# Seventh weight slot, paid for by streaming the gate rows through a two-deep ring

A Trainium2 kernel in raw Bass, reviewed for correctness before it was run.

## The reference

~~~python
import math
import jax
import jax.numpy as jnp
from jax import lax
import numpy as np
D_MODEL = 2048
BATCH = 1
SEQ = 256
DEPTH = 2
N_A_LAYERS = DEPTH // 2
N_B_LAYERS = DEPTH - N_A_LAYERS
HEAD_DIM = 128
ROT_DIM = HEAD_DIM // 4
ROPE_THETA = 500000.0
NORM_EPS = 1e-6
NEG_INF = -1e30
A_PATTERNS = ((128, 1), (512, 4), (2048, 16))
N_A_GROUPS = len(A_PATTERNS)
A_HEADS = 8
A_GROUP_WIDTH = A_HEADS * HEAD_DIM
A_QKV_WIDTH = N_A_GROUPS * 3 * A_GROUP_WIDTH
BAND_BLOCK = 128
B_HEADS = 8
B_QK_WIDTH = B_HEADS * 2 * HEAD_DIM
B_V_DIM = 2 * HEAD_DIM
B_V_WIDTH = B_HEADS * B_V_DIM
Q_BLOCK = 128
D_FF = 4 * D_MODEL
N_MOD = 6
kernel_name = "yoco_dilated_diffattn_adaln_trunk"
def rms_norm(t, gain):
    t32 = t.astype(jnp.float32)
    y = t32 * lax.rsqrt(jnp.mean(t32 * t32, axis=-1, keepdims=True) + NORM_EPS)
    return (y * gain.astype(jnp.float32)).astype(t.dtype)
def modulate(h, shift, scale):
    return h * (1.0 + scale[:, None, :]) + shift[:, None, :]
def rope_tables(positions):
    inv_freq = ROPE_THETA ** (-jnp.arange(0, ROT_DIM, 2, dtype=jnp.float32) / ROT_DIM)
    ang = positions.astype(jnp.float32)[..., None] * inv_freq
    return jnp.cos(ang)[:, :, None, :], jnp.sin(ang)[:, :, None, :]
def apply_rope(t, cos, sin):
    half = ROT_DIM // 2
    cos = cos.astype(t.dtype)
    sin = sin.astype(t.dtype)
    t1 = t[..., :half]
    t2 = t[..., half:ROT_DIM]
    return jnp.concatenate([t1 * cos - t2 * sin, t2 * cos + t1 * sin, t[..., ROT_DIM:]], axis=-1)
def rope_pairs(t, cos, sin):
    b, s, h, two, e = t.shape
    return apply_rope(t.reshape(b, s, h * two, e), cos, sin).reshape(b, s, h, two, e)
def dilated_window_attention(q, k, v, window, dilation):
    bsz, seq, heads, hd = q.shape
    sub_len = seq // dilation
    sub_win = window // dilation
    n_blk = -(-sub_len // BAND_BLOCK)
    pad = n_blk * BAND_BLOCK - sub_len
    def to_blocks(t):
        e = t.shape[-1]
        t = t.reshape(bsz, sub_len, dilation, heads, e).transpose(0, 2, 1, 3, 4)
        t = jnp.pad(t, ((0, 0), (0, 0), (0, pad), (0, 0), (0, 0)))
        return t.reshape(bsz, dilation, n_blk, BAND_BLOCK, heads, e)
    def with_prev(t):
        prev = jnp.pad(t[:, :, :-1], ((0, 0), (0, 0), (1, 0), (0, 0), (0, 0), (0, 0)))
        return jnp.concatenate([prev, t], axis=3)
    def from_blocks(t):
        e = t.shape[-1]
        t = t.reshape(bsz, dilation, n_blk * BAND_BLOCK, heads, e)[:, :, :sub_len]
        return t.transpose(0, 2, 1, 3, 4).reshape(bsz, seq, heads, e)
    qb = to_blocks(q)
    kb = with_prev(to_blocks(k))
    vb = with_prev(to_blocks(v))
    s = jnp.einsum('brnqhe,brnkhe->brnhqk', qb, kb,
                   preferred_element_type=jnp.float32) * (hd ** -0.5)
    qi = jnp.arange(BAND_BLOCK)[:, None]
    ki = jnp.arange(2 * BAND_BLOCK)[None, :]
    dist = BAND_BLOCK + qi - ki
    kpos = jnp.arange(n_blk)[:, None, None] * BAND_BLOCK - BAND_BLOCK + ki[None]
    valid = (dist >= 0) & (dist <= sub_win) & (kpos >= 0)
    s = jnp.where(valid[:, None], s, NEG_INF)
    m = jnp.max(s, axis=-1, keepdims=True)
    p = jnp.exp(s - m)
    den = jnp.sum(p, axis=-1, keepdims=True)
    o = jnp.einsum('brnhqk,brnkhe->brnqhe', p.astype(v.dtype), vb,
                   preferred_element_type=jnp.float32)
    o = o / jnp.swapaxes(den, 3, 4)
    lse = jnp.swapaxes(m + jnp.log(den), 3, 4)
    return from_blocks(o), from_blocks(lse)[..., 0]
def mixer_a(h, cos, sin, w_qkv, q_gain, k_gain, w_o):
    bsz, seq, _ = h.shape
    qkv = (h @ w_qkv).reshape(bsz, seq, N_A_GROUPS, 3, A_HEADS, HEAD_DIM)
    outs, lses = [], []
    for g, (window, dilation) in enumerate(A_PATTERNS):
        q = apply_rope(rms_norm(qkv[:, :, g, 0], q_gain[g]), cos, sin)
        k = apply_rope(rms_norm(qkv[:, :, g, 1], k_gain[g]), cos, sin)
        o, lse = dilated_window_attention(q, k, qkv[:, :, g, 2], window, dilation)
        outs.append(o)
        lses.append(lse)
    alpha = jax.nn.softmax(jnp.stack(lses), axis=0)
    o = jnp.sum(alpha[..., None] * jnp.stack(outs), axis=0)
    return o.reshape(bsz, seq, A_GROUP_WIDTH).astype(h.dtype) @ w_o
def shared_kv(x, c_act, w_ada, b_ada, g, w_k, w_v, k_gain, cos, sin):
    bsz, seq, _ = x.shape
    shift, scale = jnp.split(c_act @ w_ada + b_ada, 2, axis=-1)
    h = modulate(rms_norm(x, g), shift, scale)
    k = rms_norm((h @ w_k).reshape(bsz, seq, B_HEADS, 2, HEAD_DIM), k_gain)
    k = rope_pairs(k, cos, sin)
    v = (h @ w_v).reshape(bsz, seq, B_HEADS, B_V_DIM)
    return k, v
def differential_attention(q, k, v, lam):
    bsz, seq, heads, _, hd = q.shape
    n_blk = seq // Q_BLOCK
    qb = jnp.swapaxes(q.reshape(bsz, n_blk, Q_BLOCK, heads, 2, hd), 0, 1)
    kpos = jnp.arange(seq)
    def block(args):
        q_blk, i = args
        s = jnp.einsum('bqhce,bkhce->bhcqk', q_blk, k,
                       preferred_element_type=jnp.float32) * (hd ** -0.5)
        qpos = i * Q_BLOCK + jnp.arange(Q_BLOCK)
        s = jnp.where(kpos[None, :] <= qpos[:, None], s, NEG_INF)
        p = jax.nn.softmax(s, axis=-1)
        a = p[:, :, 0] - lam * p[:, :, 1]
        return jnp.einsum('bhqk,bkhe->bqhe', a.astype(v.dtype), v,
                          preferred_element_type=jnp.float32)
    o = lax.map(block, (qb, jnp.arange(n_blk)))
    return jnp.swapaxes(o, 0, 1).reshape(bsz, seq, heads, 2 * hd)
def mixer_b(h, k, v, cos, sin, w_q, q_gain, lam_params, subln_g, w_o, lam_init):
    bsz, seq, _ = h.shape
    q = rope_pairs(rms_norm((h @ w_q).reshape(bsz, seq, B_HEADS, 2, HEAD_DIM), q_gain), cos, sin)
    lp = lam_params.astype(jnp.float32)
    lam = jnp.exp(jnp.sum(lp[0] * lp[1])) - jnp.exp(jnp.sum(lp[2] * lp[3])) + lam_init
    o = differential_attention(q, k, v, lam)
    o = rms_norm(o, subln_g) * (1.0 - lam_init)
    return o.reshape(bsz, seq, B_V_WIDTH).astype(h.dtype) @ w_o
def sq_relu_mlp(h, w1, w2):
    return jnp.square(jax.nn.relu(h @ w1)) @ w2
def setup_inputs(seed: int = 0) -> dict:
    key = jax.random.key(seed)
    ks = jax.random.split(key, 24)
    f32 = jnp.float32
    nrm = lambda k, shape, std: jax.random.normal(k, shape, f32) * std
    ada_std = 0.5 * D_MODEL ** -0.5
    x = nrm(ks[0], (BATCH, SEQ, D_MODEL), 1.0)
    c = nrm(ks[1], (BATCH, D_MODEL), 1.0)
    positions = (jnp.arange(SEQ, dtype=jnp.int32)[None, :]
                 + jax.random.randint(ks[2], (BATCH, 1), 0, 4096, dtype=jnp.int32))
    ada_w = nrm(ks[3], (DEPTH, D_MODEL, N_MOD * D_MODEL), ada_std)
    ada_b = nrm(ks[4], (DEPTH, N_MOD * D_MODEL), 0.01)
    norm_g = 1.0 + nrm(ks[5], (DEPTH, 2, D_MODEL), 0.02)
    a_w_qkv = nrm(ks[6], (N_A_LAYERS, D_MODEL, A_QKV_WIDTH), D_MODEL ** -0.5)
    a_q_gain = 1.0 + nrm(ks[7], (N_A_LAYERS, N_A_GROUPS, HEAD_DIM), 0.02)
    a_k_gain = 1.0 + nrm(ks[8], (N_A_LAYERS, N_A_GROUPS, HEAD_DIM), 0.02)
    a_w_o = nrm(ks[9], (N_A_LAYERS, A_GROUP_WIDTH, D_MODEL), A_GROUP_WIDTH ** -0.5)
    kv_ada_w = nrm(ks[10], (D_MODEL, 2 * D_MODEL), ada_std)
    kv_ada_b = nrm(ks[11], (2 * D_MODEL,), 0.01)
    kv_norm_g = 1.0 + nrm(ks[12], (D_MODEL,), 0.02)
    kv_w_k = nrm(ks[13], (D_MODEL, B_QK_WIDTH), D_MODEL ** -0.5)
    kv_w_v = nrm(ks[14], (D_MODEL, B_V_WIDTH), D_MODEL ** -0.5)
    kv_k_gain = 1.0 + nrm(ks[15], (2, HEAD_DIM), 0.02)
    b_w_q = nrm(ks[16], (N_B_LAYERS, D_MODEL, B_QK_WIDTH), D_MODEL ** -0.5)
    b_q_gain = 1.0 + nrm(ks[17], (N_B_LAYERS, 2, HEAD_DIM), 0.02)
    b_lambda = nrm(ks[18], (N_B_LAYERS, 4, HEAD_DIM), 0.1)
    b_subln_g = 1.0 + nrm(ks[19], (N_B_LAYERS, B_V_DIM), 0.02)
    b_w_o = nrm(ks[20], (N_B_LAYERS, B_V_WIDTH, D_MODEL), B_V_WIDTH ** -0.5)
    mlp_w1 = nrm(ks[21], (DEPTH, D_MODEL, D_FF), D_MODEL ** -0.5)
    mlp_w2 = nrm(ks[22], (DEPTH, D_FF, D_MODEL), D_FF ** -0.5)
    return {"x": x, "c": c, "positions": positions, "ada_w": ada_w, "ada_b": ada_b,
            "norm_g": norm_g, "a_w_qkv": a_w_qkv, "a_q_gain": a_q_gain, "a_k_gain": a_k_gain,
            "a_w_o": a_w_o, "kv_ada_w": kv_ada_w, "kv_ada_b": kv_ada_b, "kv_norm_g": kv_norm_g,
            "kv_w_k": kv_w_k, "kv_w_v": kv_w_v, "kv_k_gain": kv_k_gain, "b_w_q": b_w_q,
            "b_q_gain": b_q_gain, "b_lambda": b_lambda, "b_subln_g": b_subln_g, "b_w_o": b_w_o,
            "mlp_w1": mlp_w1, "mlp_w2": mlp_w2}
def reference(x, c, positions, ada_w, ada_b, norm_g, a_w_qkv, a_q_gain, a_k_gain, a_w_o,
              kv_ada_w, kv_ada_b, kv_norm_g, kv_w_k, kv_w_v, kv_k_gain, b_w_q, b_q_gain,
              b_lambda, b_subln_g, b_w_o, mlp_w1, mlp_w2):
    c_act = jax.nn.silu(c)
    cos, sin = rope_tables(positions)
    k_sh = v_sh = None
    for layer in range(DEPTH):
        if layer == N_A_LAYERS:
            k_sh, v_sh = shared_kv(x, c_act, kv_ada_w, kv_ada_b, kv_norm_g, kv_w_k, kv_w_v,
                                   kv_k_gain, cos, sin)
        mod = c_act @ ada_w[layer] + ada_b[layer]
        shift_t, scale_t, gate_t, shift_m, scale_m, gate_m = jnp.split(mod, N_MOD, axis=-1)
        h = modulate(rms_norm(x, norm_g[layer, 0]), shift_t, scale_t)
        if layer < N_A_LAYERS:
            y = mixer_a(h, cos, sin, a_w_qkv[layer], a_q_gain[layer], a_k_gain[layer], a_w_o[layer])
        else:
            j = layer - N_A_LAYERS
            lam_init = 0.8 - 0.6 * math.exp(-0.3 * layer)
            y = mixer_b(h, k_sh, v_sh, cos, sin, b_w_q[j], b_q_gain[j], b_lambda[j],
                        b_subln_g[j], b_w_o[j], lam_init)
        x = x + gate_t[:, None, :] * y
        h = modulate(rms_norm(x, norm_g[layer, 1]), shift_m, scale_m)
        x = x + gate_m[:, None, :] * sq_relu_mlp(h, mlp_w1[layer], mlp_w2[layer])
    return x
_drawn_inputs = setup_inputs
def setup_inputs(seed=0):
    import zlib
    import numpy as np
    out = dict(_drawn_inputs(seed))
    spreads = {}
    factors = {'norm_g': 4.348,
     'a_q_gain': 8.0,
     'a_k_gain': 8.0,
     'kv_ada_b': 8.0,
     'kv_norm_g': 8.0,
     'kv_k_gain': 8.0,
     'b_q_gain': 8.0,
     'b_lambda': 7.625,
     'b_subln_g': 8.0}
    for name, (base, spread) in spreads.items():
        noise = np.random.default_rng([zlib.crc32(name.encode()), seed]).standard_normal(out[name].shape)
        drawn = base * np.exp(spread * noise) if base else spread * noise
        out[name] = jnp.asarray(drawn.astype(out[name].dtype))
    for name, factor in factors.items():
        out[name] = (out[name] * factor).astype(out[name].dtype)
    return out
~~~

## The kernel before

This version passed the check below.

Parts that the change does not touch are left out, as marked.

~~~python
import math
from contextlib import ExitStack
import numpy as np
import concourse.bass as bass
from concourse import mybir
P = 128
SEQ = 256
T = SEQ // P
D = 2048
KT = D // P
NC = 512
PK = 2
PIECES = KT // PK
QK = 4
SLOTS = 6
ADA_SLOTS = 2
HD = 128
HEADS_A = 8
GROUPS = 3
D_FF = 4 * D
ROT = 32
HALF = ROT // 2
EPS = 1e-6
NEG = -1e30
SCALE = float(HD) ** -0.5
LAM_INIT = 0.8 - 0.6 * math.exp(-0.3)
LAYERS = 2
MAPS = 4
V_C, V_G = 0, 1
(S_SHIFT_T0, S_SCALE_T0, S_SHIFT_M0, S_SCALE_M0, S_SHIFT_T1, S_SCALE_T1, S_SHIFT_KV, S_SCALE_KV, S_SHIFT_M1,
 S_SCALE_M1) = range(10)
GATES = 4
GATE = 10
SECTIONS = (S_SHIFT_M0, S_SCALE_M0, GATE + 0, GATE + 1, S_SHIFT_T1, S_SCALE_T1, S_SHIFT_KV, S_SCALE_KV, S_SCALE_M1,
            GATE + 2, S_SHIFT_M1, GATE + 3)
GAIN_OF = {S_SCALE_T0: 0, S_SCALE_M0: 1, S_SCALE_T1: 2, S_SCALE_KV: 4, S_SCALE_M1: 3}
def dots_until(*sections):
    return (2 + max(SECTIONS.index(x) + 1 for x in sections)) * KT
ALU = mybir.AluOpType
ACT = mybir.ActivationFunctionType
# ... lines 41 to 62 left out
FIRST_PIECES = 4
FIRST_CHUNKS = 4
FIRST_SPLIT = 3
ADA_QKV = [((g, c), j) for g, c, js in (
# ... lines 67 to 73 left out
DRAIN = 2
HOLD = 4
ADA_WO = after((0, 2), first=3)
ADA_GATE = after((1, 3, 5, 7), (0, 2, 4, 6), (0, 2, 4, 6))
ADA_FIRST = after((1, 3, 5, 7), (0, 2, 5, 7), (0, 2, 5, 7), (0, 2, 5), (0, 2, 4), first=3)
ADA_MLP = after(*[(0, 3, 5)] * 5, (0,), *[(0, 3, 5)] * 5, (0,), *[(0, 3, 5)] * 5, (0,),
                (0, 3, 5), (0, 3, 5), (0, 2, 5, 7), (0, 2, 5), (0, 2, 4))
ADA_Q = after((), (0, 5, 7), (0, 5, 7), (0, 5, 7), (0, 3, 6), (0, 5, 7), (0,))
ADA_V = after((6, 7), (5, 7), (0, 6), (5, 7), (0, 6), (1, 2), (), (5, 6), (4, 5, 6), (0, 2, 5), first=2)
ADA_GATE_B = after((1, 3, 5, 7), (0, 2, 4, 6), (0, 2, 4, 6))
def trunk(nc, gate_rows, x_in, vecs_in, pos_in, gain_rot_in, gain_cols_in, subg_in, lamb_in, ada_in, bias_cols_in, w_in, out):
    ctx = ExitStack()
    with ctx:
        def sb(name, shape, dt=F32):
            return ctx.enter_context(nc.sbuf_tensor(name, shape, dt))
        sems = {}
        def sem(name):
            if name not in sems:
                sems[name] = ctx.enter_context(nc.semaphore(name))
            return sems[name]
        sb("pad", [P, 96])
        with nc.sbuf_tensor("w_lo", [P, SLOTS, PK * NC], F32R) as w_lo:
            pass
        w_raw = sb("w_raw", [P, SLOTS, PK * NC])
        w_hi = sb("w_hi", [P, SLOTS, PK * NC], F32R)
        ada_raw = sb("ada_raw", [P, ADA_SLOTS, D])
        c_row = sb("c_row", [P, D])
        gate = sb("gate", [P, 4, NC])
        xs = sb("xs", [P, T, D])
        work = sb("work", [P, 2 * D])
        hT = sb("hT", [P, 2, KT, T * P], F32R)
        st_a = sb("st_a", [P, T * NC])
        st_b = sb("st_b", [P, T * NC])
        st_x = sb("st_x", [P, T * NC])
        pT = sb("pT", [P, 2, 3 * P])
        masks = sb("masks", [P, 4, 3 * P], BF16)
        gain_rot = sb("gain_rot_sb", [P, 10, ROT])
        gain_cols = sb("gain_cols_sb", [P, 10])
        subg = sb("subg_sb", [P, 2 * HD])
        ident = sb("ident", [P, P])
        ones = sb("ones", [P, P])
        vec = sb("vec", [P, 6, KT])
        c_act = sb("c_act", [P, KT])
        modc = sb("modc", [P, 10, KT])
        biasc = sb("biasc", [P, GATE + GATES, KT])
        gate_cols = sb("gate_cols", [P, GATES, 32])
        gate_turned = sb("gate_turned", [P, GATES, 32])
        cos8 = sb("cos8", [P, T * MAPS, ROT])
        sin8 = sb("sin8", [P, T * MAPS, 2, HALF])
        small = sb("small", [P, 64])
# ... lines 124 to 147 left out
        rstdv = sb("rstdv", [P, 2])
        inv_freq = sb("inv_freq", [P, HALF])
        pos_f = sb("pos_f", [P, T])
        turns = sb("turns", [P, T * HALF])
        scratch = sb("scratch", [P, 1])
        marks = sb("marks", [P, PIECES])
        scratch_g = sb("scratch_g", [P, 1])
        scratch_a = sb("scratch_a", [P, 1])
        pos_i = sb("pos_i", [P, T], I32)
        sb("skip", [P, 192])
        with nc.sbuf_tensor("mid_hi", [P, KT, T * P], F32R) as mid_hi, \
                nc.sbuf_tensor("mid_lo", [P, KT, T * P], F32R) as mid_lo:
            pass
        qT = sb("qT", [P, 16, T * P])
        kT = sb("kT", [P, MAPS, T * P])
        vv = sb("vv", [P, T, NC])
        sm = sb("sm", [P, MAPS, 3 * P])
        rot = sb("rot", [P, 2, T * MAPS, ROT])
        residue_i = sm[:, 0, 0:2 * P].bitcast(I32)
# ... lines 167 to 171 left out
        main = [[ctx.enter_context(nc.psum_tensor(f"main{p}{t}", [P, NC], F32)) for t in range(T)] for p in range(2)]
        tr = [ctx.enter_context(nc.psum_tensor(f"tr{b}", [P, NC], F32)) for b in range(2)]
        sc = ctx.enter_context(nc.psum_tensor("sc", [P, NC], F32))
        ov = ctx.enter_context(nc.psum_tensor("ov", [P, NC], F32))
        hT_hi, hT_lo = hT[:, 0], hT[:, 1]
        sta = st_a[:, :].rearrange("p (t n) -> p t n", t=T)
        stb = st_b[:, :].rearrange("p (t n) -> p t n", t=T)
        stx = st_x[:, :].rearrange("p (t n) -> p t n", t=T)
        gate_flat = gate[:, :, :].rearrange("p n c -> p (n c)")
        gate_parts = gate_rows.rearrange("g (k q r) -> g q k r", q=4, r=32)
        c_banks = [main[0][0], main[0][1], main[1][0], main[1][1]]
        xnT = work[:, :].rearrange("p (k n) -> p k n", n=T * P)
        group_out = work[:, 0:D].rearrange("p (h t e) -> p h t e", t=T, e=HD)
        v_ahead = work[:, D:D + T * NC].rearrange("p (t n) -> p t n", t=T)
        turn = gate[:, 2, 0:T * P].rearrange("p (t n) -> p t n", t=T)
        head_out = work[:, :].rearrange("p (h t e) -> p h t e", t=T, e=2 * HD)
        wv = w_in.rearrange("(n p) c -> n p c", p=P)
        av = ada_in.rearrange("(n p) c -> n p c", p=P)
        raw_in = [sem(f"raw_in{s}") for s in range(SLOTS)]
        hi_done = sem("hi_done")
        lo_done = sem("lo_done")
        mm_done = sem("mm_done")
        ada_in = [sem(f"ada_in{s}") for s in range(ADA_SLOTS)]
        ada_start_in = [sem(f"ada_start_in{s}") for s in range(len(ada_start))]
        ada_used = sem("ada_used")
        c_ready, c_wide, c_spread = sem("c_ready"), sem("c_wide"), sem("c_spread")
        gate_col, gate_turn, gate_out, gate_in = sem("gate_col"), sem("gate_turn"), sem("gate_out"), sem("gate_in")
        read_out = [sem(f"read_out{p}") for p in range(2)]
        tr_free = [sem(f"tr_free{b}") for b in range(2)]
        vec_full = sem("vec_full")
        hT_full, mid_full, qk_full, pt_full = sem("hT_full"), sem("mid_full"), sem("qk_full"), sem("pt_full")
        modulated = sem("modulated")
        hT_split = sem("hT_split")
        turn_ready, x_kept = sem("turn_ready"), sem("x_kept")
        hi_part = sem("hi_part")
        sc_full, sc_free = sem("sc_full"), sem("sc_free")
# ... lines 208 to 224 left out
        def _(sp):
            n = Counts()
            def weight_piece():
                n["w"].up()
                s = (n["w"].n - 1) % SLOTS
                sp.wait_ge(mm_done, n["w"].n)
                sp.dma_start(w_raw[:, s, :], wv[n["w"].n - 1]).then_inc(raw_in[s], 16)
            def ada_piece():
                n["ada"].up()
                s = (n["ada"].n - 1) % ADA_SLOTS
                sp.wait_ge(ada_used, n["ada"].n)
                sp.dma_start(ada_raw[:, s, :], av[n["ada"].n - 1]).then_inc(ada_in[s], 16)
            def gate_write(g):
                sp.wait_ge(gate_turn, g + 1)
                for q in range(4):
                    sp.dma_start(gate_parts[g, q], gate_turned[32 * q:32 * q + KT, g, :]).then_inc(gate_out, 16)
            def gate_read(g, updates):
                sp.wait_ge(gate_out, 64 * (g + 1))
                if updates:
                    sp.wait_ge(x_done, updates)
                sp.dma_start(gate_flat, gate_rows[g].partition_broadcast(P)).then_inc(gate_in, 16)
            def chunk(ch, pieces=PIECES, ada=(), then={}):
                for j in range(pieces):
                    weight_piece()
                    if (ch, j) in ada:
                        ada_piece()
                    if j in then:
                        then[j]()
            sp.dma_start(cols_in[0:96, :], vecs_in).then_inc(vec_in, 16)
            sp.dma_start(biasc[:, :, :], bias_cols_in).then_inc(bias_in, 16)
            sp.dma_start(xs[:, :, :], x_in.rearrange("(t p) d -> p t d", p=P)).then_inc(x_in_done, 16)
            def first_ada(i):
                s = i % len(ada_start)
                if i >= len(ada_start):
                    sp.wait_ge(ada_used, ADA_SLOTS + i + 1 - len(ada_start))
                sp.dma_start(ada_start[s], av[i]).then_inc(ada_start_in[s], 16)
            for a in range(FIRST_PIECES):
                first_ada(a)
            weight_piece()
            sp.dma_start(pos_i[:, :], pos_in).then_inc(small_in, 16)
            sp.dma_start(st_a[:, 0:NC], lamb_in.partition_broadcast(P)).then_inc(small_in, 16)
            for j in range(1, PIECES):
                for a in range(2):
# ... lines 268 to 273 left out
            for _ in range(FIRST_CHUNKS - 1):
                weight_piece()
            n["ada"].up(2 * KT)
            sp.dma_start(gain_rot[:, :, :].rearrange("p g e -> p (g e)"),
                         gain_rot_in.partition_broadcast(P)).then_inc(gain_in, 16)
            sp.dma_start(gain_cols[ROT:P, :], gain_cols_in).then_inc(gain_in, 16)
            sp.dma_start(subg[:, :], subg_in.partition_broadcast(P)).then_inc(gain_in, 16)
            for g in range(GROUPS):
                for c in group_chunks(g):
                    chunk((g, c), ada=ADA_QKV)
            gate_steps = {0: {3: lambda: gate_write(0)}, 1: {2: lambda: gate_read(0, 0)}}
            for ch in range(4):
                chunk(ch, PIECES // 2, ADA_WO, gate_steps.get(ch, {}))
            chunk(0)
            gate_steps = {3: {5: lambda: gate_write(1), 7: lambda: gate_read(1, 4)}}
            for ch in range(8):
                chunk(ch, ada=ADA_GATE + ADA_FIRST, then=gate_steps.get(ch, {}))
            for ch in range(8 + 8 + 7):
                chunk(ch, ada=ADA_MLP)
            for ch in range(4):
                chunk(ch, ada=ADA_Q)
            gate_steps = {2: {3: lambda: gate_write(2), 6: lambda: gate_read(2, 4 + 16)}}
            for ch in range(12):
                chunk(ch, ada=[(c - 4, j) for c, j in ADA_Q] + ADA_V, then=gate_steps.get(ch, {}))
            chunk(0)
            gate_steps = {3: {1: lambda: gate_write(3), 4: lambda: gate_read(3, 4 + 16 + 4)}}
            for ch in range(8):
                chunk(ch, ada=ADA_GATE_B, then=gate_steps.get(ch, {}))
            for _ in range(2):
                for ch in range(8):
                    chunk(ch)
            for ch in range(7):
                chunk(ch)
            rows = out.rearrange("(t p) d -> p t d", p=P)
            for c in range(3):
                sp.wait_ge(x_done, 4 + 16 + 4 + 12 + c + 1)
                sp.dma_start(rows[:, :, cols(c, NC)], xs[:, :, cols(c, NC)]).then_inc(stored, 16)
            for t in range(T):
                sp.wait_ge(*((x_half, 4), (x_done, 4 + 16 + 4 + 16))[t])
                sp.dma_start(rows[:, t, cols(3, NC)], xs[:, t, cols(3, NC)]).then_inc(stored, 16)
            sp.wait_ge(stored, 5 * 16)
        @block.tensor
        def _(pe):
# ... lines 317 to 320 left out
            def claim_main(par):
                n[f"ro{par}"].up()
                pe.wait_ge(read_out[par], n[f"ro{par}"].n)
            def gemm(par, pairs, hi, lo, side=None, ready=None):
                claim_main(par)
                for j in range(pairs):
# ... lines 327 to 357 left out
            def unit(u):
# ... lines 359 to 364 left out
                last.then_inc(hT_full, 1)
            def gemm_leave(par, pairs, hi, lo, side=None, units=True):
                claim_main(par)
                for j in range(pairs - HOLD):
# ... lines 369 to 382 left out
            def gemm_arrive(par):
# ... lines 384 to 401 left out
                for j in range(HOLD, PIECES):
                    s = next_piece()
                    pe.wait_ge(hT_split, made + HOLD + j + 1)
                    piece(par, PIECES, hT_hi, hT_lo, j, s, range(T)).then_inc(mm_done, 1)
            def gemm_turned(banks, side=None):
                for j in range(KT // QK):
                    s = next_piece()
# ... lines 409 to 417 left out
            def pair_transposes(b, source):
# ... lines 419 to 422 left out
                return last
            def build(pairs=PIECES, source=None, modulate=True, ahead=4, between=0):
                first, made, made_split = [n["tr0"].n, n["tr1"].n], [0], n["split"].n
                n["split"].up(pairs if modulate else 0)
# ... lines 427 to 453 left out
            def scores(m, q0=0):
                def step():
# ... lines 456 to 460 left out
                    pe.matmul(sc[:, 0:P], q[:, 0:P], k[:, 0:P], start=True, stop=True)
                    pe.matmul(sc[:, P:3 * P], q[:, P:2 * P], k[:, :], start=True, stop=True).then_inc(sc_full, 1)
                return step
            def p_transposes(i, m, ready, name):
# ... lines 465 to 476 left out
            def wait_pt(i, later=0):
                pe.wait_ge(tr_free[i], n[f"tr{i}"].n + 1 - later)
            def values_ready(par, back):
                pe.wait_ge(read_out[par], n[f"ro{par}"].n + 1 - back)
            def pv_pair(pair, par, back, later=(0, 0)):
                def step():
                    pe.wait_ge(ov_free, n["ov"].up())
# ... lines 484 to 489 left out
            def pv_ahead(pair):
# ... lines 491 to 496 left out
                return step
            def pv_head(h, back, later=0):
                def step():
                    pe.wait_ge(ov_free, n["ov"].up())
# ... lines 501 to 503 left out
                return step
            def attn_a(par, back):
                pt = [[p_transposes(i, 2 * pair + i, p_done, "p") for i in range(2)] for pair in range(2)]
                return ({m: [scores(m)] for m in range(MAPS)},
                        {0: pt[0], 1: [pv_pair(0, par, back)], 2: pt[1], 3: [pv_pair(1, par, back)]})
            def attn_b(q0, back):
                pt = [p_transposes(h, 2 * h, mix_done, "mix") for h in range(2)]
                return ({m: [scores(m, q0)] for m in range(MAPS)},
                        {1: pt, 2: [pv_head(0, back)], 4: [pv_head(1, back, back)]})
            def also(side, *others):
# ... lines 514 to 517 left out
                return side
            def all_of(*sides):
                for side in sides:
                    for j in sorted(side):
                        for step in side[j]:
                            step()
            head_claim = {}
            def head_transposes(j, source=None):
                def step():
                    claim_tr(j % 2)
# ... lines 528 to 534 left out
                return step
            def first_two(pairs, early, side, by_pair=False):
                order = [(c, j) for c in range(2) for j in range(early)]
                order += [(c, j) for j in range(early, pairs) for c in range(2)] if by_pair else [
                    (c, j) for c in range(2) for j in range(early, pairs)]
                for i, (c, j) in enumerate(order):
                    if j == 0:
                        claim_main(c)
                    s = next_piece()
                    if c == 0:
                        pe.wait_ge(tr_free[j % 2], head_claim[j] + 1)
                    piece(c, pairs, hT_hi, hT_lo, j, s, range(T)).then_inc(mm_done, 1)
                    for step in side.get(i, ()):
                        step()
            qk = {3: [qk_transposes]}
            pe.sem_inc(mm_done, SLOTS)
            pe.wait_ge(consts, 2)
            pe.wait_ge(vec_in, 16)
            claim_tr(0)
            pe.transpose(tr[0][:, 0:96], cols_in[0:96, :], ident[0:96, 0:96]).then_inc(vec_full, 1)
            def spread_c():
                for q in range(4):
                    for k in range(4):
                        last = pe.matmul(c_banks[q][:, cols(k, P)], c_act[:, 4 * q + k:4 * q + k + 1].to_broadcast([P, P]),
                                         ident[:, :], start=True, stop=True)
                    last.then_inc(c_wide, 1)
            def first_transposes(j):
# ... lines 562 to 687 left out
            n["split"].up(PIECES)
            gemm(0, *h, side=qk, ready=lambda j: pe.wait_ge(hT_split, kept_split + j + 1))
            gemm(1, *h, side=qk)
            def heads(kt, t):
# ... lines 692 to 715 left out
        def _(act):
            n = Counts()
            def split():
# ... lines 719 to 721 left out
                act.activation(w_hi[:, s, :], w_raw[:, s, :], ACT.Copy).then_inc(hi_done, 1)
            def chunk(pieces, side=None):
                for j in range(pieces + 1):
                    for step in (side or {}).get(j, ()):
                        step()
                    if j < pieces:
                        split()
            def ended(back):
                act.wait_ge(mm_done, n["w"].n + SLOTS - back)
            def chained(ins):
                ins.then_inc(seq_a, 1)
                act.wait_ge(seq_a, n["seq"].up())
            def qk_stats(par, back=4, places=None):
                def step():
                    ended(back)
# ... lines 737 to 776 left out
            def move_pts():
                n["pt"].up(2)
                for i in range(2):
                    act.wait_ge(pt_full, n["pt"].n - 1 + i)
                    act.activation(pT[:, i, :], tr[i][:, 0:3 * P], ACT.Copy).then_inc(tr_free[i], 1)
            def values(par, back=4):
                def step():
                    ended(back)
                    act.activation(vv[:, 0, :], main[par][0][:, :], ACT.Copy)
                    act.activation(vv[:, 1, :], main[par][1][:, :], ACT.Copy).then_inc(read_out[par], 1)
                return step
            def exps():
# ... lines 789 to 823 left out
            def squares_of(c):
                def step():
                    act.wait_ge(x_done, n["x"].up())
                    squares(c)
                return step
# ... lines 829 to 845 left out
            def dots(count):
                act.wait_ge(ada_used, ADA_SLOTS + count)
            def high(j, sections, first=False, back=4):
                bank = tr[j % 2]
                def step():
# ... lines 851 to 855 left out
                    if sections:
                        if first:
                            dots(FIRST_PIECES * (j + 1))
                            if j >= 2:
                                act.wait_ge(mm_done, SLOTS + FIRST_CHUNKS * (j - 1))
                        if n["modulated"].n >= 2:
                            act.wait_ge(hT_split, n["modulated"].n - 1)
# ... lines 863 to 1081 left out
        def _(dve):
# ... lines 1083 to 1097 left out
            def ada_piece():
# ... lines 1099 to 1103 left out
                if SECTIONS[i] >= GATE and kt == KT - 1:
                    dve.wait_ge(ada_used, ADA_SLOTS + 2 * KT + n["landed"].n)
                    g = SECTIONS[i] - GATE
                    dve.transpose(gate_turned[:, g, :], gate_cols[:, g, :]).then_inc(gate_turn, 1)
            def first_ada(j, a):
                i = FIRST_PIECES * j + a
                fills, s = divmod(i, len(ada_start))
                dve.wait_ge(ada_start_in[s], 16 * (fills + 1))
                dot(ada_start[s], (S_SHIFT_T0, S_SCALE_T0)[a // PK], PK * j + a % PK)
            def chunk(ch, pieces, side=None, ada=()):
                for j in range(pieces + 1):
                    for step in (side or {}).get(j, ()):
# ... lines 1116 to 1178 left out
            def merged():
                settled()
                dve.sem_inc(den_inv, 1)
            def merge(quad, pair, den_too=True):
                def step():
                    dve.wait_ge(ov_full, n["ov"].up())
# ... lines 1185 to 1223 left out
            def low(j, source, done):
                dve.tensor_tensor(hT_lo[:, PK * j:PK * (j + 1), :].rearrange("p k n -> p (k n)"), source,
                                  hT_hi[:, PK * j:PK * (j + 1), :].rearrange("p k n -> p (k n)").bitcast(F32),
                                  ALU.subtract).then_inc(done, 1)
            def pair(j, keep=False, first=False):
                def step():
                    dve.wait_ge(hi_part, n["hi"].up())
# ... lines 1231 to 1275 left out
            def low_unit(u, keep):
                t, quad = divmod(u, 2)
                def step():
                    for j in (2 * quad, 2 * quad + 1):
                        dve.wait_ge(hi_part, n["hi"].up())
                        if j % 2 and not keep:
                            dve.memset(marks[:, u:u + 1], 0.0).then_inc(tr_free[u % 2], 1)
                        part = hT_hi[:, PK * j:PK * (j + 1), cols(t, P)]
                        dve.tensor_tensor(hT_lo[:, PK * j:PK * (j + 1), cols(t, P)],
                                          stb[:, u % 2, cols(j % 2, PK * P)].rearrange("p (k n) -> p k n", k=PK),
                                          part.bitcast(F32), ALU.subtract).then_inc(hT_split, 1)
                return step
            def leave(t, back=0):
                def step():
                    if t == 0:
                        dve.wait_ge(tile_done, n["tile"].up())
                    else:
                        ended(back)
                    settled()
                    scaled_y = dve.tensor_tensor(sta[:, t, :], main[1][t][:, :], gate[:, 3, :], ALU.mult)
                    chained(scaled_y)
                    if t == 1:
                        dve.sem_inc(read_out[1], 1)
                    xc = xs[:, t, cols(3, NC)]
                    dve.tensor_tensor(xc, xc, sta[:, t, :], ALU.add).then_inc((x_half, x_done)[t], 1)
                return step
            def arrive(keep=False, soon=False):
                def counted():
                    n["hT"].up(PIECES)
# ... lines 1305 to 1316 left out
            def x_recip():
                dve.wait_ge(x_rms, n["xr"].up())
                dve.reciprocal(rstdx[:, :], rmsx[:, :]).then_inc(x_rstd, 1)
                dve.wait_ge(x_rstd, 1)
                dve.wait_ge(consts, 1)
                for t in range(T):
                    last = dve.tensor_scalar(turn[:, t, :], ident[:, :], rstdx[:, t:t + 1], None, ALU.mult)
                last.then_inc(turn_ready, 1)
            def ended(back):
                dve.wait_ge(mm_done, n["w"].n + SLOTS - back)
            def update(c, back=4, fresh=False):
                def step():
                    ended(back)
                    if fresh:
                        dve.wait_ge(gate_in, n["gate"].up(16))
                    settled()
                    for t in range(T):
                        last = dve.tensor_tensor(stb[:, t, :], main[c % 2][t][:, :], gate[:, c, :], ALU.mult)
                    last.then_inc(read_out[c % 2], 1)
                    settled()
                    for t in range(T):
                        xc = xs[:, t, cols(c, NC)]
                        last = dve.tensor_tensor(xc, xc, stb[:, t, :], ALU.add)
                    last.then_inc(x_done, 1)
                return step
            dve.sem_inc(ada_used, ADA_SLOTS)
            for done in tr_free:
# ... lines 1344 to 1445 left out
                                  7: [merge(1, 1)]})
                    qkv_chunk(1, {4: [invert_rms], 5: [rope(GROUPS + g)]})
                qkv_chunk(2, {})
                qkv_chunk(3, {4: [invert_rms, sc4[0]], 5: [rope(g), sc4[1]], 6: [sc4[2]], 7: [sc4[3]],
                              8: [running_max(0)]})
                qkv_chunk(4, {4: [invert_rms], 5: [rope(GROUPS + g), merge(0, 0)],
                              7: [merge(0, 1)], 8: [*([invert_den(0)] if last else [])]})
                if not last:
                    qkv_chunk(5, {4: [sc4[0]], 5: [sc4[1]], 6: [sc4[2]], 7: [sc4[3]], 8: [running_max(1)]})
            dve.wait_ge(consts, 4)
            dve.wait_ge(gain_in, 16 * 3)
            first_group()
            group(1, False)
            group(GROUPS - 1, True)
            n["qk"].up(4 * MAPS * GROUPS // 2)
            n["pt"].up(2 * (4 * GROUPS - 2))
            sc4 = [mask_scores(m, masks[:, GROUPS - 1, :]) for m in range(MAPS)]
            lows = [low_of_heads(j) for j in range(PIECES)]
            def all_exps():
                dve.wait_ge(p_done, 2 * MAPS * GROUPS)
            chunk(0, PIECES // 2, {1: [sc4[0]], 2: [sc4[1]], 3: [sc4[2], *lows[0:2]],
                                   4: [sc4[3], running_max(1), all_exps, den_update, move_pt]})
            chunk(1, PIECES // 2, {1: [merge(1, 0, False), merged, move_pt],
                                   2: [lows[2], merge(1, 1, False), merged], 4: [lows[3]]})
            chunk(2, PIECES // 2, {2: [update(0, 3, fresh=True)], 4: [update(1)]})
            chunk(3, PIECES // 2, {4: [update(2)]}, ADA_WO)
            def mlp(ada, first_ada):
                chunk(0, PIECES, arrive(soon=bool(ada)))
                def mid_rows():
                    for kp in range(2):
                        dve.wait_ge(mid_full, n["mid"].up())
                        dve.wait_ge(hi_part, n["hi"].up())
                        dve.tensor_tensor(mid_lo[:, cols(kp, PK), :], tr[kp][:, :].rearrange("p (k n) -> p k n", k=PK),
                                          mid_hi[:, cols(kp, PK), :].bitcast(F32), ALU.subtract).then_inc(tr_free[kp], 1)
# ... lines 1480 to 1495 left out
                def mid_turned(half):
                    def step():
                        dve.wait_ge(hi_part, n["hi"].up())
                        dve.tensor_tensor(mid_lo[:, cols(half, PK), :],
                                          sta[:, half % 2, :].rearrange("p (k n) -> p k n", k=PK),
                                          mid_hi[:, cols(half, PK), :].bitcast(F32), ALU.subtract).then_inc(mid_split, 1)
                    return step
                def block(i, last=False):
                    first = i == 0
                    sides = [{2: [mid_turned(2 * c - 2)], 4: [sum_turned(i, 2 * c - 1)], 6: [mid_turned(2 * c - 1)],
                              8: [sum_turned(i, 2 * c)]} for c in range(1, 4)]
                    if first:
                        sides[0] = {7: [mid_rows], 8: [sum_turned(i, 2)]}
                    sides += [{2: [mid_turned(6)], 4: [sum_turned(i, 7)], 6: [mid_turned(7)]}]
                    sides += [{4: [update(c, fresh=first and c == 0)]} for c in range(3)]
                    for c in range(7):
                        chunk(c if first else 8 * (i - 1) + c, PIECES, sides[c], first_ada if first else ada)
                    if not last:
                        chunk(7 if first else 8 * (i - 1) + 7, PIECES, {4: [update(3)], 8: [sum_turned(i + 1, 0)]},
                              first_ada if first else ada)
                for i in range(4):
                    block(i, i == 3)
            mlp(ADA_MLP, ADA_GATE + ADA_FIRST)
            for ch in range(4):
                chunk(ch, PIECES, {4: [invert_rms], 5: [rope(8, 2)],
                                   8: [move_tile1(qT[:, (ch - 1) * MAPS:ch * MAPS, :], 8, 2)]} if ch else
                      arrive(True), ADA_Q)
            causal = [mask_scores(m, masks[:, 3, :]) for m in range(MAPS)]
            kv_ada = [(c - 4, j) for c, j in ADA_Q] + ADA_V
            def section_chunk(ch, side):
                chunk(ch, PIECES, side, kv_ada)
            side = {j + 1: [kept_low(j)] for j in range(PIECES)}
# ... lines 1528 to 1532 left out
            n["p"].up(2 * MAPS * GROUPS)
            section_chunk(1, {4: [invert_rms], 5: [rope(6, 2)], 8: [move_tile1(k4, 6, 2)]})
            for u in range(1, 4):
                side = {4: [causal[0]], 5: [causal[1], negate_max(0)], 6: [causal[2]], 7: [causal[3], negate_max(1)],
                        8: [mix(0)]}
                section_chunk(2 * u, side)
                section_chunk(2 * u + 1, {1: [mix(1)], 4: [move_pt, invert_rms], 5: [rope(6, 2)],
                                          6: [sub_norm(2 * u - 2)], 8: [move_tile1(k4, 6, 2), sub_norm(2 * u - 1)]})
            section_chunk(8, {1: [causal[0]], 2: [causal[1], negate_max(0)], 3: [causal[2], *lows[0:2]],
                              4: [causal[3], negate_max(1)], 5: [*lows[2:4], mix(0)], 6: [*lows[4:6], mix(1)],
                              8: [move_pt]})
            section_chunk(9, {1: [sub_norm(6)], 2: [sub_norm(7)], 4: [lows[6]], 5: [lows[7]]})
            section_chunk(10, {2: [update(0, fresh=True)], 4: [update(1)]})
            section_chunk(11, {4: [update(2)]})
            mlp((), ADA_GATE_B)
            leave(0)()
            leave(1)()
        @block.gpsimd
        def _(pool):
            n = Counts()
            def chained(ins):
                ins.then_inc(seq_g, 1)
                pool.wait_ge(seq_g, n["seq"].up())
            def stage(pairs, source):
                for j in pairs:
                    if n["hT"].n > 1:
                        pool.wait_ge(hT_full, n["hT"].n - 1)
                    n["hT"].up()
                    for dst, src, scale in source(j, stx[:, j % 2, :]):
                        last = pool.tensor_scalar(dst, src, scale, 1.0, ALU.mult, ALU.mult)
                    last.then_inc(staged, 1)
            def x_rows(j, dst):
                return [(dst[:, t * PK * P:(t + 1) * PK * P], xs[:, t, j * PK * P:(j + 1) * PK * P],
                         rstdx[:, t:t + 1]) for t in range(T)]
            def head_rows(j, dst):
                return [(dst[:, (t * PK + k) * P:(t * PK + k + 1) * P], group_out[:, PK * j + k, t, :],
                         rden[:, (PK * j + k) * T + t:(PK * j + k) * T + t + 1]) for t in range(T) for k in range(PK)]
            chained(pool.memset(ident[:, :], 0.0))
            pool.affine_select(out=ident[:, :], in_=ident[:, :], compare_op=ALU.not_equal, fill=1.0, base=0,
                               pattern=[[-1, P]], channel_multiplier=1).then_inc(consts, 1)
            pool.memset(ones[:, :], 1.0).then_inc(consts, 1)
            pool.iota(dist[:, :], base=P, pattern=[[-1, P]], channel_multiplier=1).then_inc(dist_done, 1)
            pool.memset(m_old[:, :, :], NEG)
            pool.memset(den[:, :, :], 0.0)
            chained(pool.memset(masks[:, :, :], 0.0))
            pool.wait_ge(residue_done, 1)
            for g in range(1, GROUPS):
                for b in range(3):
                    pool.tensor_copy(masks[:, g, b * P:(b + 1) * P], residue[:, (g - 1) * P:g * P])
            chained(pool.memset(scratch_g[:, :], 0.0))
            for g in range(4):
                for b in (0, 2):
# ... lines 1585 to 1587 left out
            last = pool.affine_select(out=masks[:, 0, P:2 * P], in_=masks[:, 0, P:2 * P], compare_op=ALU.is_ge,
                                      fill=NEG, base=0, pattern=[[1, P]], channel_multiplier=-1)
            last.then_inc(consts, 1)
            pool.wait_ge(modulated, PIECES // 2)
            pool.memset(group_out[:, :, :, :], 0.0).then_inc(consts, 1)
            n["hT"].up(PIECES)
            pool.wait_ge(den_inv, 1)
            stage(range(2), head_rows)
            n["hT"].up(2)
            def arrive(updates):
                for t in range(T):
                    n["hT"].up(2)
                    pool.wait_ge(x_rstd, updates + t)
                    pool.wait_ge(hT_full, n["hT"].n - 2)
                    pool.tensor_scalar(stx[:, 1, :], xs[:, t, cols(1, NC)], rstdx[:, t:t + 1], 1.0, ALU.mult,
                                       ALU.mult).then_inc(staged, 1)
# ... lines 1604 to 1608 left out
def kernel(**inputs):
# ... lines 1610 to 1627 left out
    def turned_pieces(w):
        k, m = w.shape
        return w.reshape(k // (QK * P), QK, P, m // (T * P), T * P).transpose(3, 0, 2, 1, 4).reshape(-1, PK * NC)
    def first_two(rows, early, by_pair=False):
        w = rows.reshape(4, -1, P, PK * NC)
        late = w[0:2, early:]
# ... lines 1634 to 1671 left out
    for name, a in arrays.items():
        args.append(nc.dram_tensor(name, a.shape, mybir.dt.from_np(a.dtype), kind="ExternalInput").ap())
    args.append(nc.dram_tensor("out", (SEQ, D), F32, kind="ExternalOutput").ap())
    gate_rows = nc.dram_tensor("gate_rows", (GATES, D), F32, kind="Internal").ap()
# ... lines 1676 to 1679 left out
~~~

## The change

The change deepens the weight ring from six slots to seven so that the sync queue can prefetch one more piece ahead of the matmuls. The space comes from halving `gate`: its four 512-column chunks are now loaded one at a time into two alternating buffers, each with its own semaphore, just ahead of the residual update that uses them. The MLP therefore reloads its gate row once per block. The `ones` constant and some padding are also removed, and the `consts` waits drop by one to match.

~~~diff
--- before.py
+++ after.py
@@ -11,9 +11,9 @@
 NC = 512
 PK = 2
 PIECES = KT // PK
 QK = 4
-SLOTS = 6
+SLOTS = 7
 ADA_SLOTS = 2
 HD = 128
 HEADS_A = 8
 GROUPS = 3
@@ -90,16 +90,15 @@
         def sem(name):
             if name not in sems:
                 sems[name] = ctx.enter_context(nc.semaphore(name))
             return sems[name]
-        sb("pad", [P, 96])
         with nc.sbuf_tensor("w_lo", [P, SLOTS, PK * NC], F32R) as w_lo:
             pass
         w_raw = sb("w_raw", [P, SLOTS, PK * NC])
         w_hi = sb("w_hi", [P, SLOTS, PK * NC], F32R)
         ada_raw = sb("ada_raw", [P, ADA_SLOTS, D])
         c_row = sb("c_row", [P, D])
-        gate = sb("gate", [P, 4, NC])
+        gate = sb("gate", [P, 2, NC])
         xs = sb("xs", [P, T, D])
         work = sb("work", [P, 2 * D])
         hT = sb("hT", [P, 2, KT, T * P], F32R)
         st_a = sb("st_a", [P, T * NC])
@@ -110,9 +109,8 @@
         gain_rot = sb("gain_rot_sb", [P, 10, ROT])
         gain_cols = sb("gain_cols_sb", [P, 10])
         subg = sb("subg_sb", [P, 2 * HD])
         ident = sb("ident", [P, P])
-        ones = sb("ones", [P, P])
         vec = sb("vec", [P, 6, KT])
         c_act = sb("c_act", [P, KT])
         modc = sb("modc", [P, 10, KT])
         biasc = sb("biasc", [P, GATE + GATES, KT])
@@ -153,9 +151,9 @@
         marks = sb("marks", [P, PIECES])
         scratch_g = sb("scratch_g", [P, 1])
         scratch_a = sb("scratch_a", [P, 1])
         pos_i = sb("pos_i", [P, T], I32)
-        sb("skip", [P, 192])
+        sb("skip", [P, 64])
         with nc.sbuf_tensor("mid_hi", [P, KT, T * P], F32R) as mid_hi, \
                 nc.sbuf_tensor("mid_lo", [P, KT, T * P], F32R) as mid_lo:
             pass
         qT = sb("qT", [P, 16, T * P])
@@ -182,9 +180,9 @@
         c_banks = [main[0][0], main[0][1], main[1][0], main[1][1]]
         xnT = work[:, :].rearrange("p (k n) -> p k n", n=T * P)
         group_out = work[:, 0:D].rearrange("p (h t e) -> p h t e", t=T, e=HD)
         v_ahead = work[:, D:D + T * NC].rearrange("p (t n) -> p t n", t=T)
-        turn = gate[:, 2, 0:T * P].rearrange("p (t n) -> p t n", t=T)
+        turn = gate[:, 1, 0:T * P].rearrange("p (t n) -> p t n", t=T)
         head_out = work[:, :].rearrange("p (h t e) -> p h t e", t=T, e=2 * HD)
         wv = w_in.rearrange("(n p) c -> n p c", p=P)
         av = ada_in.rearrange("(n p) c -> n p c", p=P)
         raw_in = [sem(f"raw_in{s}") for s in range(SLOTS)]
@@ -194,9 +192,10 @@
         ada_in = [sem(f"ada_in{s}") for s in range(ADA_SLOTS)]
         ada_start_in = [sem(f"ada_start_in{s}") for s in range(len(ada_start))]
         ada_used = sem("ada_used")
         c_ready, c_wide, c_spread = sem("c_ready"), sem("c_wide"), sem("c_spread")
-        gate_col, gate_turn, gate_out, gate_in = sem("gate_col"), sem("gate_turn"), sem("gate_out"), sem("gate_in")
+        gate_col, gate_turn, gate_out = sem("gate_col"), sem("gate_turn"), sem("gate_out")
+        gate_in = [sem(f"gate_in{p}") for p in range(2)]
         read_out = [sem(f"read_out{p}") for p in range(2)]
         tr_free = [sem(f"tr_free{b}") for b in range(2)]
         vec_full = sem("vec_full")
         hT_full, mid_full, qk_full, pt_full = sem("hT_full"), sem("mid_full"), sem("qk_full"), sem("pt_full")
@@ -237,13 +236,24 @@
             def gate_write(g):
                 sp.wait_ge(gate_turn, g + 1)
                 for q in range(4):
                     sp.dma_start(gate_parts[g, q], gate_turned[32 * q:32 * q + KT, g, :]).then_inc(gate_out, 16)
-            def gate_read(g, updates):
-                sp.wait_ge(gate_out, 64 * (g + 1))
-                if updates:
-                    sp.wait_ge(x_done, updates)
-                sp.dma_start(gate_flat, gate_rows[g].partition_broadcast(P)).then_inc(gate_in, 16)
+            def gate_load(g, c):
+                updates = n["gate"].n
+                n["gate"].up()
+                if c == 0:
+                    sp.wait_ge(gate_out, 64 * (g + 1))
+                if updates >= 2:
+                    sp.wait_ge(x_done, updates - 1)
+                sp.dma_start(gate[:, c % 2, :], gate_rows[g, cols(c, NC)].partition_broadcast(P)).then_inc(gate_in[c % 2], 16)
+            def first_gates(g):
+                gate_load(g, 0)
+                gate_load(g, 1)
+            def block_gates(ch, g):
+                if ch % 8 == 0:
+                    return {3: lambda: gate_load(g, 1)} if ch else {}
+                c = {5: 2, 6: 3, 7: 0}.get(ch % 8)
+                return {} if c is None else {3: lambda: gate_load(g, c)}
             def chunk(ch, pieces=PIECES, ada=(), then={}):
                 for j in range(pieces):
                     weight_piece()
                     if (ch, j) in ada:
@@ -280,31 +290,29 @@
             sp.dma_start(subg[:, :], subg_in.partition_broadcast(P)).then_inc(gain_in, 16)
             for g in range(GROUPS):
                 for c in group_chunks(g):
                     chunk((g, c), ada=ADA_QKV)
-            gate_steps = {0: {3: lambda: gate_write(0)}, 1: {2: lambda: gate_read(0, 0)}}
+            gate_steps = {0: {3: lambda: gate_write(0)}, 1: {2: lambda: first_gates(0)}, 3: {3: lambda: gate_load(0, 2)}}
             for ch in range(4):
                 chunk(ch, PIECES // 2, ADA_WO, gate_steps.get(ch, {}))
-            chunk(0)
-            gate_steps = {3: {5: lambda: gate_write(1), 7: lambda: gate_read(1, 4)}}
+            chunk(0, then={1: lambda: gate_load(0, 3)})
+            gate_steps = {3: {5: lambda: gate_write(1), 7: lambda: first_gates(1)}}
             for ch in range(8):
-                chunk(ch, ada=ADA_GATE + ADA_FIRST, then=gate_steps.get(ch, {}))
+                chunk(ch, ada=ADA_GATE + ADA_FIRST, then=gate_steps.get(ch, block_gates(ch, 1)))
             for ch in range(8 + 8 + 7):
-                chunk(ch, ada=ADA_MLP)
+                chunk(ch, ada=ADA_MLP, then=block_gates(8 + ch, 1))
             for ch in range(4):
                 chunk(ch, ada=ADA_Q)
-            gate_steps = {2: {3: lambda: gate_write(2), 6: lambda: gate_read(2, 4 + 16)}}
+            gate_steps = {2: {3: lambda: gate_write(2), 6: lambda: first_gates(2)},
+                          11: {3: lambda: gate_load(2, 2), 4: lambda: gate_load(2, 3)}}
             for ch in range(12):
                 chunk(ch, ada=[(c - 4, j) for c, j in ADA_Q] + ADA_V, then=gate_steps.get(ch, {}))
             chunk(0)
-            gate_steps = {3: {1: lambda: gate_write(3), 4: lambda: gate_read(3, 4 + 16 + 4)}}
+            gate_steps = {3: {1: lambda: gate_write(3), 4: lambda: first_gates(3)}}
             for ch in range(8):
-                chunk(ch, ada=ADA_GATE_B, then=gate_steps.get(ch, {}))
-            for _ in range(2):
-                for ch in range(8):
-                    chunk(ch)
-            for ch in range(7):
-                chunk(ch)
+                chunk(ch, ada=ADA_GATE_B, then=gate_steps.get(ch, block_gates(ch, 3)))
+            for ch in range(8 + 8 + 7):
+                chunk(ch, then=block_gates(8 + ch, 3))
             rows = out.rearrange("(t p) d -> p t d", p=P)
             for c in range(3):
                 sp.wait_ge(x_done, 4 + 16 + 4 + 12 + c + 1)
                 sp.dma_start(rows[:, :, cols(c, NC)], xs[:, :, cols(c, NC)]).then_inc(stored, 16)
@@ -547,9 +555,9 @@
                     for step in side.get(i, ()):
                         step()
             qk = {3: [qk_transposes]}
             pe.sem_inc(mm_done, SLOTS)
-            pe.wait_ge(consts, 2)
+            pe.wait_ge(consts, 1)
             pe.wait_ge(vec_in, 16)
             claim_tr(0)
             pe.transpose(tr[0][:, 0:96], cols_in[0:96, :], ident[0:96, 0:96]).then_inc(vec_full, 1)
             def spread_c():
@@ -1288,12 +1296,13 @@
             def leave(t, back=0):
                 def step():
                     if t == 0:
                         dve.wait_ge(tile_done, n["tile"].up())
+                        dve.wait_ge(gate_in[1], 16 * n["gate1"].up())
                     else:
                         ended(back)
                     settled()
-                    scaled_y = dve.tensor_tensor(sta[:, t, :], main[1][t][:, :], gate[:, 3, :], ALU.mult)
+                    scaled_y = dve.tensor_tensor(sta[:, t, :], main[1][t][:, :], gate[:, 1, :], ALU.mult)
                     chained(scaled_y)
                     if t == 1:
                         dve.sem_inc(read_out[1], 1)
                     xc = xs[:, t, cols(3, NC)]
@@ -1323,16 +1332,15 @@
                     last = dve.tensor_scalar(turn[:, t, :], ident[:, :], rstdx[:, t:t + 1], None, ALU.mult)
                 last.then_inc(turn_ready, 1)
             def ended(back):
                 dve.wait_ge(mm_done, n["w"].n + SLOTS - back)
-            def update(c, back=4, fresh=False):
+            def update(c, back=4):
                 def step():
                     ended(back)
-                    if fresh:
-                        dve.wait_ge(gate_in, n["gate"].up(16))
+                    dve.wait_ge(gate_in[c % 2], 16 * n[f"gate{c % 2}"].up())
                     settled()
                     for t in range(T):
-                        last = dve.tensor_tensor(stb[:, t, :], main[c % 2][t][:, :], gate[:, c, :], ALU.mult)
+                        last = dve.tensor_tensor(stb[:, t, :], main[c % 2][t][:, :], gate[:, c % 2, :], ALU.mult)
                     last.then_inc(read_out[c % 2], 1)
                     settled()
                     for t in range(T):
                         xc = xs[:, t, cols(c, NC)]
@@ -1451,9 +1459,9 @@
                 qkv_chunk(4, {4: [invert_rms], 5: [rope(GROUPS + g), merge(0, 0)],
                               7: [merge(0, 1)], 8: [*([invert_den(0)] if last else [])]})
                 if not last:
                     qkv_chunk(5, {4: [sc4[0]], 5: [sc4[1]], 6: [sc4[2]], 7: [sc4[3]], 8: [running_max(1)]})
-            dve.wait_ge(consts, 4)
+            dve.wait_ge(consts, 3)
             dve.wait_ge(gain_in, 16 * 3)
             first_group()
             group(1, False)
             group(GROUPS - 1, True)
@@ -1466,9 +1474,9 @@
             chunk(0, PIECES // 2, {1: [sc4[0]], 2: [sc4[1]], 3: [sc4[2], *lows[0:2]],
                                    4: [sc4[3], running_max(1), all_exps, den_update, move_pt]})
             chunk(1, PIECES // 2, {1: [merge(1, 0, False), merged, move_pt],
                                    2: [lows[2], merge(1, 1, False), merged], 4: [lows[3]]})
-            chunk(2, PIECES // 2, {2: [update(0, 3, fresh=True)], 4: [update(1)]})
+            chunk(2, PIECES // 2, {2: [update(0, 3)], 4: [update(1)]})
             chunk(3, PIECES // 2, {4: [update(2)]}, ADA_WO)
             def mlp(ada, first_ada):
                 chunk(0, PIECES, arrive(soon=bool(ada)))
                 def mid_rows():
@@ -1506,9 +1514,9 @@
                               8: [sum_turned(i, 2 * c)]} for c in range(1, 4)]
                     if first:
                         sides[0] = {7: [mid_rows], 8: [sum_turned(i, 2)]}
                     sides += [{2: [mid_turned(6)], 4: [sum_turned(i, 7)], 6: [mid_turned(7)]}]
-                    sides += [{4: [update(c, fresh=first and c == 0)]} for c in range(3)]
+                    sides += [{4: [update(c)]} for c in range(3)]
                     for c in range(7):
                         chunk(c if first else 8 * (i - 1) + c, PIECES, sides[c], first_ada if first else ada)
                     if not last:
                         chunk(7 if first else 8 * (i - 1) + 7, PIECES, {4: [update(3)], 8: [sum_turned(i + 1, 0)]},
@@ -1541,9 +1549,9 @@
             section_chunk(8, {1: [causal[0]], 2: [causal[1], negate_max(0)], 3: [causal[2], *lows[0:2]],
                               4: [causal[3], negate_max(1)], 5: [*lows[2:4], mix(0)], 6: [*lows[4:6], mix(1)],
                               8: [move_pt]})
             section_chunk(9, {1: [sub_norm(6)], 2: [sub_norm(7)], 4: [lows[6]], 5: [lows[7]]})
-            section_chunk(10, {2: [update(0, fresh=True)], 4: [update(1)]})
+            section_chunk(10, {2: [update(0)], 4: [update(1)]})
             section_chunk(11, {4: [update(2)]})
             mlp((), ADA_GATE_B)
             leave(0)()
             leave(1)()
@@ -1569,9 +1577,8 @@
                          rden[:, (PK * j + k) * T + t:(PK * j + k) * T + t + 1]) for t in range(T) for k in range(PK)]
             chained(pool.memset(ident[:, :], 0.0))
             pool.affine_select(out=ident[:, :], in_=ident[:, :], compare_op=ALU.not_equal, fill=1.0, base=0,
                                pattern=[[-1, P]], channel_multiplier=1).then_inc(consts, 1)
-            pool.memset(ones[:, :], 1.0).then_inc(consts, 1)
             pool.iota(dist[:, :], base=P, pattern=[[-1, P]], channel_multiplier=1).then_inc(dist_done, 1)
             pool.memset(m_old[:, :, :], NEG)
             pool.memset(den[:, :, :], 0.0)
             chained(pool.memset(masks[:, :, :], 0.0))
~~~

## The check

The check is the build for the chip, then a run in the instruction-level simulator with its race detector on. The run must end, and the outputs must be finite and agree with the reference within bounds. The ways it can end:

A. it passes
B. a data race: two accesses to the same memory (SBUF, PSUM or DRAM) that nothing orders, a PSUM bank conflict among them
C. a semaphore race: a wait that different increments can meet, or an increment or clear that is not ordered with a wait and can change what the wait sees
D. deadlock or hang: instructions wait on each other for ever, whether the build finds the cycle, the simulator stops, or the run times out
E. NaN or inf turns up in an output or on the way
F. wrong values: finite, but they differ from the reference by more than the check allows
G. a read of memory that was never written or still holds another tile's data, or an access out of bounds
H. the build refuses the kernel: no space, an operand or instruction that the hardware rules do not allow, or a check of the builder such as low-precision accumulation
I. the chip stops the program with an error

## The review, before the run

**SBUF space (least trusted).** `w_raw` and `w_hi` grow by 4096 B each per partition, while `w_lo` shares `w_raw`'s bytes. The savings are 4096 (`gate`), 384 (`pad`), 512 (`ones`) and 512 (`skip`), so the net growth is 2688 B.

The visible tensors, with small ones rounded to 32 B, sum to about 211,600 B. The Trainium skill's "SBUF — State Buffer" page gives about 208 KiB usable, or 212,992 B. That leaves roughly 1.3 KB for the omitted declarations between `small` and `rstdv`, which look like small statistics. It is tight but plausible, and 256 B of `skip` remain that could still have been cut.

**Overlays.** `w_lo` is allocated and freed just before `w_raw`, both at seven slots. `mid_hi` and `mid_lo` (32 KiB) still match `qT`+`kT`+`vv`+`sm`+`rot` (16+4+4+6+2 KiB).

**Gate ring, overwrite.** Load i (0-based) goes to buffer i%2 because c always cycles 0,1,2,3. It waits for `x_done >= i-1`, so update i-2, the last reader of that buffer, has finished. `x_done` rises on the add that follows the settled multiply, or on `leave(1)`.

**Gate ring, counts.** Loads number 4+16+4+16 = 40.
- `block_gates` yields chunks 2, 3 and 0 at ch%8 = 5, 6 and 7, and chunk 1 at the next multiple of 8.
- With `first_gates` at ch 3, the MLP sequence is 0,1,2,3 four times, ending at index 30.
- Updates also number 40, with each `leave` pair standing for chunk 3.
- Each parity has 20 loads and 20 waits, and `leave(0)` takes the `gate1` count.
- Only one DMA per `gate_in[p]` can be in flight.
- The lambdas capture per-call locals.

**Deadlock: sync queue blocked on `x_done`.**
- (0,2) sits after the last WO piece and needs `update(0)` from DVE chunk 2. `update(2)`, which needs this load, runs after that same piece is split.
- (0,3) sits after the second MLP piece, base+18, which needs 18-7 = 11 WO pieces consumed. WO chunk 2 completes 12 before the held tile-by-tile chunk, so even a tensor queue waiting on `leave(0)` leaves this load reachable.
- MLP: the load of chunk 2 at ch 5 needs `update(0)` from chunk 4. Chunk 3 at ch 6 needs chunk 5's update, chunk 0 at ch 7 needs chunk 6's, and chunk 1 at ch 8 needs chunk 7's. Each is a chunk earlier.
- Layer B: (2,2) and (2,3) at section 11, j 3 and 4, need the updates in section 10. `update(2)` at step 4 of section 11 needs pieces already issued.

**DRAM ordering.** `gate_load(g, 0)` waits `gate_out >= 64*(g+1)`, which is all four writes. Later chunks follow on the same queue.

**`turn` alias.** It moves from `gate[:, 2]` to `gate[:, 1]`. The first gate load that overwrites it is still at WO chunk 1, j 2, behind `mm_done` and `gate_out`, long after the first transposes. `x_recip` waits on a literal `x_rstd` 1, which points to a single early use.

**Seven slots.** Slot refill waits `mm_done >= n`, with `SLOTS` preloaded. `ended` and the visible ACT wait use the constant. The ordering implied by a piece's arrival weakens from n-6 to n-7. The `low_of_heads` writes still hold under that alone: in section 8, step 3 implies base-4, which covers j up to 3 when j 0 and 1 are needed. Step 6 implies base-1, which covers j 4 and 5.

**`consts`.** The Pool increments are now `ident` 1, masks 2, `group_out` 3. The tensor queue needs only `ident`, so its wait of 1 is right. The DVE wait of 3 covers masks and `group_out`. A leftover use of `ones`, or an unadjusted `consts` wait in omitted code, would break the build or hang; none is visible.

**Shapes and numerics.** `gate_rows[g, cols(c, NC)].partition_broadcast(P)` is [128, 512], matching `gate[:, c % 2, :]`. `gate_flat` is now unused in the visible code. The arithmetic is unchanged.

Chances: A 80%, B 4%, C 1%, D 4%, E 0.5%, F 1.5%, G 1%, H 7.5%, I 0.5%.
Forecast: A.

## The result

The version passed the check. It also gave the right result on a Trainium2 chip.

## Which parts matter

Each of these was run through the same check:

- the change without its part at lines 1295 to 1455 (from `scaled_y = dve.tensor_tensor(sta[:, t, :], main[1][t][:, :], gate[:, 3`) of the kernel before: was refused by the build ("IndexError: index 2 for dimension 1 is out of range [0, 2) for [128, 2, 512]. Note bass does not support negative indexing. /   line 1089, in trunk: @block.vector /   line 1480, in _: chunk(3, PIECES // 2, {4: [update(2)]}, ADA_WO)")

## Why

The version passed the check and gave the right result on a chip. What follows is why the risky places hold.

**Space.** One more slot costs 4096 B per partition in each of `w_raw` and `w_hi`, so 8192 B. The change gives back 4096 (`gate`), 384 (`pad`), 512 (`ones`) and 512 (`skip`), which leaves a net growth of 2688 B. The build accepted it. The margin cannot be read off, because part of the tensor declarations is left out. The overlays keep their sizes: `w_lo` and `w_raw` both scale with `SLOTS`, and `mid_hi` plus `mid_lo` (32 KiB) still match `qT` through `rot`.

**Overwriting a gate buffer.** Counted from 0, load i writes buffer i % 2 and waits under `if updates >= 2: sp.wait_ge(x_done, updates - 1)`, that is, for i - 1 finished updates. The newest of those is update i - 2, the last reader of that buffer. Its `x_done` comes from the final add, after the multiply that reads the gate.
- One lower would let a load overwrite a buffer still being read.
- One higher would hang. At `first_gates(1)`, load 5 would wait for update 4, which runs at step 4 of MLP chunk 4. The sync queue would stand after piece 7 of chunk 3, with the pieces that step follows not yet issued.

Neither slip was run.

**Reading a gate buffer.** Loads number 4 + 16 + 4 + 16 = 40, and so do the updates, with each `leave` pair counting once. `leave` takes its `gate1` count only at t == 0, so each parity has 20 loads and 20 waits. Load i starts only after update i - 2, which itself waited for load i - 2, so at most one DMA per semaphore is in flight. With a single `gate_in`, `first_gates` would put two DMAs on it. The Trainium skill's page "DMA: Bandwidth & Descriptors" says such a wait can then pass early. That variant was not run.

**A blocked sync queue.** Each load stands where the update it waits for needs only pieces already issued.
- (0,2) follows the last WO piece, and `update(0)` runs in WO chunk 2.
- (0,3) stands after the 18th piece counted from the first WO piece, which needs 11 of them consumed, and twelve precede the held chunk 3.
- In the MLP the loads at chunks 5, 6, 7 and 8 wait for updates one chunk earlier.
- In layer B both late loads stand in chunk 11, and their updates are in chunk 10.

The run ended, so it met no such cycle.

**DRAM rows.** A load with c == 0 waits for `gate_out` at 64 * (g + 1), which is four writes of 16 for each row up to and including g. The loads of the other columns follow on the same queue.

**`turn`.** It now lies in `gate[:, 1]`. The first gate load that overwrites it is (0,1), still in WO chunk 1, where the old `gate_read(0, 0)` overwrote the whole of `gate`.

**`consts`.** Without `ones`, Pool raises it to 1 (`ident`), 2 (masks) and 3 (`group_out`). The waits of 1 and 3 match. A wait left at 4 could never be met; this was not run.

**The part left out.** Without the Vector-engine edits from `scaled_y` in `leave` through `update` to the `consts` wait, the build refused `gate[:, c, :]` at c == 2, in `update(2)`. That shows the halved buffer and the `c % 2` index belong together. It stopped before any run, so it says nothing about the semaphore waits.

**Not settled.** No run isolates the `x_done` distance, the split semaphore, the places of the loads or the seventh slot. The omitted code that relies on the ring's depth is vouched for only by the full run. No timing is shown.

## On a chip

The chip run gave the right result, so here little is left open beyond timing, which nothing shown measures. One right run does not prove an ordering; the split of `gate_in` rests on the code and on the skill's account of two DMAs sharing a semaphore.

## The review in hindsight

The forecast of A was right. The step that decided it was the treatment of the gate ring as numbered loads against numbered updates: "Load i (0-based) goes to buffer i%2" with the wait `x_done >= i-1`, then 40 loads against 40 updates, 20 per parity. The second deciding step was placing each load among the weight pieces, above all (0,3), where it worked out 18-7 = 11 against the twelve pieces before the held chunk.

The review put least trust in SBUF space and gave H 7.5%. Its growth of 2688 B is correct, and the rest of the doubt lay in declarations that are left out, so it could not be closed by reading. It also named the match between the new DMA shape and `gate[:, c % 2, :]`; the run with a part left out concerns the Vector engine's index into the same halved buffer, not the DMA. No real flaw shows.

## What to carry to other kernels

When a whole buffer becomes a two-deep ring, number the loads and the uses over the entire program, and check that load i waits until use i - 2 has finished, and that a wait for any later use cannot block the queue for ever. Give each slot its own DMA semaphore, and count increments and waits per slot. For every load that can block an issuing queue, list what that queue must already have issued for the awaited step to run. Change the buffer's size and every index into it together: here the halved buffer with the Vector engine's old indices was refused by the build.
